# A change to a kernel

A Trainium2 kernel in Tile. Each change is traced through the code before it is run; then its result is given, and at the end why.

## The inputs

From the reference program:

~~~python
D_MODEL = 1024
BATCH = 1
SEQ = 2048
DEPTH = 2
CHUNK = 64
N_META = 16
EPS = 1e-6
N_EVEN = (DEPTH + 1) // 2
N_ODD = DEPTH // 2
CONV_W = 4
LRU_WIDTH = D_MODEL
LRU_BLOCKS = 4
LRU_BLOCK = LRU_WIDTH // LRU_BLOCKS
RG_LRU_C = 8.0
SSD_WIDTH = D_MODEL
SSD_HEAD_DIM = 64
SSD_HEADS = SSD_WIDTH // SSD_HEAD_DIM
SSD_GROUPS = 2
SSD_HPG = SSD_HEADS // SSD_GROUPS
SSD_STATE = 128
SSD_CHUNK = CHUNK
SSD_CONV_DIM = SSD_WIDTH + 2 * SSD_GROUPS * SSD_STATE
EVEN_SPLITS = (LRU_WIDTH, 2 * LRU_WIDTH, 2 * LRU_WIDTH + SSD_WIDTH,
               2 * LRU_WIDTH + SSD_WIDTH + SSD_CONV_DIM)
EVEN_IN = 2 * LRU_WIDTH + SSD_WIDTH + SSD_CONV_DIM + SSD_HEADS
EVEN_MIX = LRU_WIDTH + SSD_WIDTH
SB_HEADS = 16
SB_HEAD_DIM = D_MODEL // SB_HEADS
SB_WIDTH = SB_HEADS * SB_HEAD_DIM
SB_BLOCK = 128
ODD_IN = 4 * SB_WIDTH
kernel_name = 'hybrid_rglru_ssd_stickbreaking_meta'
~~~

The reference program's inputs, by name, type and shape:

~~~text
x: float32 [1, 2048, 1024]
meta: float32 [16, 1024]
even_norm: float32 [1, 1024]
even_w_in: float32 [1, 1024, 4624]
lru_conv_w: float32 [1, 4, 1024]
lru_conv_b: float32 [1, 1024]
lru_w_a: float32 [1, 4, 256, 256]
lru_b_a: float32 [1, 1024]
lru_w_x: float32 [1, 4, 256, 256]
lru_b_x: float32 [1, 1024]
lru_lambda: float32 [1, 1024]
ssd_conv_w: float32 [1, 4, 1536]
ssd_conv_b: float32 [1, 1536]
ssd_dt_bias: float32 [1, 16]
ssd_a_log: float32 [1, 16]
ssd_d: float32 [1, 16]
ssd_norm: float32 [1, 1024]
even_w_out: float32 [1, 2048, 1024]
odd_norm: float32 [1, 1024]
odd_w_in: float32 [1, 1024, 4096]
odd_w_out: float32 [1, 1024, 1024]
final_norm: float32 [1024]
~~~

## The kernel

This version passes the check below. Parts that the changes do not touch are left out, as marked.

~~~python
from contextlib import ExitStack
import concourse.bass as bass
import concourse.tile as tile
from concourse import mybir
from concourse.masks import make_identity
from concourse._compat import with_exitstack
F32 = mybir.dt.float32
F32R = mybir.dt.float32r
F16 = mybir.dt.float16
I32 = mybir.dt.int32
AF = mybir.ActivationFunctionType
ALU = mybir.AluOpType
# ... lines 13 to 15 left out
P = 128
D = 1024
KT = 8
NM = 16
SEQ = 2048
L = NM + SEQ
# ... lines 22 to 33 left out
DMA_T = 0.65
EVAC = 400.0
WPRI = 60.0
D_OFF = 0.0
D_MM = 0.0
D_TWO = 4
# ... lines 40 to 45 stand in the diff
U0R = 2.9
PH = -10.0
U_RK = 1.7
# ... lines 49 to 51 left out
B_OPS = 3
B_BUF = {}
B_TR = 2
TILES = [(0, NM)] + [(NM + P * i, P) for i in range(SEQ // P)]
NT = len(TILES)
# ... lines 57 to 62 left out
class Op:
    __slots__ = ("eng", "dur", "fn", "prio", "lat", "deps", "succ", "nd", "allocs", "bufs", "fin", "ready", "seq", "rank")
class Planner:
    XLAT = 0.2
    MARGIN = 0.25
    def __init__(self, bufs, alloc, fixed):
        self.nb, self.alloc, self.fixed, self.ops = bufs, alloc, fixed, []
    def buf(self, tag, form=None, rank=None):
        return Buf(tag, form, rank)
    def op(self, eng, dur, fn, r=(), w=(), deps=(), prio=0.0, lat=0.0, rank=None):
        o = Op()
        o.eng, o.dur, o.fn, o.prio, o.lat = eng, dur, fn, prio, lat
        o.rank = prio if rank is None else rank
        o.succ, o.allocs, o.bufs, o.fin, o.ready, o.seq = [], [], [], None, 0.0, len(self.ops)
        ds = set(deps)
        for lst, wr in ((r, False), (w, True)):
            for b in lst:
                b, key = b if isinstance(b, tuple) else (b, None)
                if b not in o.bufs:
                    o.bufs.append(b)
                    b.users.append(o)
                    if b.first is None:
                        b.first = o
                        if b.tag is not None:
                            o.allocs.append(b)
                    elif b.tag is not None:
                        ds.add(b.first)
                st = b.state.setdefault(key, [None, []])
                if wr:
                    if st[0] is not None:
                        ds.add(st[0])
                    ds.update(st[1])
                    st[0], st[1] = o, []
                else:
                    if st[0] is not None:
                        ds.add(st[0])
                    st[1].append(o)
        ds.discard(o)
        o.deps = ds
        o.nd = len(ds)
        for x in ds:
            x.succ.append(o)
        self.ops.append(o)
        return o
    def run(self):
        engs = sorted({o.eng for o in self.ops})
# ... lines 109 to 112 left out
        for o in self.ops:
            for b in o.bufs:
                b.left = len(b.users)
            if o.nd == 0:
                avail[o.eng].append(o)
# ... lines 118 to 140 left out
        while done < len(self.ops):
# ... lines 142 to 168 left out
            for x in o.succ:
                x.nd -= 1
                d = 0.0 if x.eng == e and not o.lat else (self.MARGIN if x.eng == "T" else self.XLAT)
                x.ready = max(x.ready, o.fin + d)
                if x.nd == 0:
                    avail[x.eng].append(x)
        self.total = max(clk.values())
@with_exitstack
def trunk_kernel(ctx: ExitStack, tc: tile.TileContext, a: dict, out: bass.AP, stop=None):
    nc = tc.nc
    V, S, G, T = nc.vector, nc.scalar, nc.gpsimd, nc.tensor
    def pool(name, bufs=1, side="left", space=None, stack=None):
        kw = dict(name=name, bufs=bufs, reuse_waits="tile")
        if space is not None:
            kw["space"] = space
        if side == "right":
            kw["side"] = "right"
        return (stack or ctx).enter_context(tc.tile_pool(**kw))
# ... lines 187 to 195 left out
    ya_d = dram.tile([2, P, KT, L], F16, name="ya_d")
    xbc_d = dram.tile([P, 12, L], F32, name="xbc_d")
    z_d = dram.tile([L, D], F32, name="z_d")
    ac_d = dram.tile([HEADS, NT, P], F32, name="ac_d")
    h1_d = dram.tile([L, D], F32, name="h1_d")
# ... lines 201 to 210 left out
    uh = slab.tile([P, KT, L], F16, name="uh")
    ul = slab.tile([P, KT, L], F16, name="ul")
    def rows(t):
        t0, n = TILES[t]
        return meta if t == 0 else x[0, t0 - NM:t0 - NM + n, :]
    def pow2_floor(dst, src):
        V.tensor_scalar(out=dst, in0=src, scalar1=1e-30, scalar2=None, op0=ALU.max)
        V.tensor_scalar(out=dst.bitcast(I32), in0=dst.bitcast(I32), scalar1=EXP_MASK,
                        scalar2=None, op0=ALU.bitwise_and)
    def rstd_of(ss, n, width, k=1.0):
        r = small.tile([P, 1], F32, name="rstd")
        V.tensor_scalar(out=r[:n], in0=ss[:n], scalar1=1.0 / (width * k * k),
# ... lines 223 to 230 left out
        V.reciprocal(out=s, in_=p2)
        V.tensor_scalar(out=s, in0=s, scalar1=16384.0, scalar2=None, op0=ALU.mult)
        c = small.tile([P, 1], F32, name="wc", bufs=8)
        V.tensor_scalar(out=c, in0=p2, scalar1=2.0 ** -24, scalar2=None, op0=ALU.mult)
        return s, c
    class WPrep:
        def __init__(self, wp, ps_pool, g, width, groups):
            self.wp, self.ps, self.g, self.width = wp, ps_pool, g, width
            self.groups, self.raws, self.ready = groups, {}, {}
        def load(self, i):
            if i >= len(self.groups):
# ... lines 242 to 248 stand in the diff
            if i >= len(self.groups):
                return
            raw, n = self.raws[i]
# ... lines 252 to 258 left out
        def split(self, i):
            if i >= len(self.groups):
                return
            raw, n = self.raws.pop(i)
            s, c = self.ready[i]
            hi = self.wp.tile([P, KT, self.width], F16, name="whi", bufs=2)
            lo = self.wp.tile([P, KT, self.width], F16, name="wlo", bufs=2)
            S.activation(out=hi[:, :, :n], in_=raw[:, :, :n], func=AF.Copy, scale=s)
            V.scalar_tensor_tensor(out=lo[:, :, :n], in0=raw[:, :, :n], scalar=s, in1=hi[:, :, :n],
                                   op0=ALU.mult, op1=ALU.subtract)
            self.ready[i] = hi, lo, c
        def take(self, i):
            return self.ready.pop(i)
    def mm3(ps, lhs, rhs, nk, start=True, stop=True):
# ... lines 273 to 301 left out
    def split_transposed(src, n, hi, lo, k0, c0, ps_pool):
        tr = ps_pool.tile([P, 4, P], F32, name="tr", bufs=2)
        for k in range(4):
            T.transpose(tr[:, k, :n], src[:n, k * P:(k + 1) * P], ident[:n, :n])
        S.activation(out=hi[:, k0:k0 + 4, c0:c0 + n], in_=tr[:, :, :n], func=AF.Copy)
        V.tensor_tensor(out=lo[:, k0:k0 + 4, c0:c0 + n], in0=tr[:, :, :n],
                        in1=hi[:, k0:k0 + 4, c0:c0 + n], op=ALU.subtract)
    def normalise(src, n, junk):
        ss = small.tile([P, 1], F32, name="ss")
        S.activation(out=junk[:n], in_=src[:n], func=AF.Square, accum_out=ss[:n])
        r = rstd_of(ss, n, D, 1024.0)
        V.tensor_scalar(out=src[:n], in0=src[:n], scalar1=r[:n], scalar2=None, op0=ALU.mult)
    groups = [w_in0[:, 0:256], w_in0[:, 4608:4624], w_in0[:, 1024:1280]]
    for j in range(1, 4):
        groups.append(w_in0[:, 256 * j:256 * j + 256])
        groups.append(w_in0[:, 1024 + 256 * j:1280 + 256 * j])
    for j in range(6):
        groups.append(w_in0[:, 3072 + 256 * j:3328 + 256 * j])
    for j in range(4):
        groups.append(w_in0[:, 2048 + 256 * j:2304 + 256 * j])
    sB = ExitStack()
# ... lines 323 to 333 left out
    wp = pool("wp", stack=sA)
    psA = pool("psA", bufs=1, space=PSUM, stack=sA)
    prep = WPrep(wp, psA, gain[:, :, 0:1], 256, groups)
    prep_load, prep_scale, prep_split = prep.load, prep.scale, prep.split
    ready = prep.ready
    def feature_chunk(hi, lo, h, c0, n):
        ps = psA.tile([P, 512], F32, name="acc", bufs=4)
        mm3(ps[:, :n],
            (lambda k: hi[:, k, h * P:(h + 1) * P], lambda k: lo[:, k, h * P:(h + 1) * P]),
# ... lines 343 to 346 left out
        S.activation(out=xin[:, 3:3 + n], in_=ps[:, :n], func=AF.Copy, scale=cvec)
# ... lines 348 to 352 left out
        S.activation(out=dst[:, c0:c0 + n], in_=ps[:, :n], func=AF.Identity, scale=wlast, bias=bv)
# ... lines 354 to 358 left out
    lxp = pool("lxp", side="right", stack=sl)
    class XBlock:
        def __init__(self, gi, j):
            self.hi, self.lo, c = ready.pop(gi)
            self.c, self.j, self.xp, self.lx, self.wl = c, j, [None, None], [], []
            for h in range(2):
                wl = small.tile([P, 1], F32, name="wlx", bufs=4)
                V.tensor_scalar(out=wl, in0=prm[:, 2 * j + h, 3:4], scalar1=c, scalar2=None, op0=ALU.mult)
                self.wl.append(wl)
                self.lx.append(lxp.tile([P, L], F32, name="lx", bufs=2))
        def chunk(self, h, c0, n):
            kt = 2 * self.j + h
            ps = feature_chunk(self.hi, self.lo, h, c0, n)
            self.xp[h] = conv_block(lxp, ps, c0, n, self.c, prm[:, kt, 0:3], prm[:, kt, 4:5], self.wl[h],
                                    self.xp[h], self.lx[h])
    def gate_weights(pl, j, i, par=None):
        nm = ("lru_w_a", "lru_w_x")[i]
        t = {}
        def load():
            t["raw"] = lxp.tile([P, 2, 256], F32, name="graw", bufs=1)
# ... lines 379 to 385 left out
        steps = [("SP", 0.65, load, 3.0), ("S", 0.5, high, 0.0), ("V", 0.6, low, 0.0)]
        for eng, dur, fn, lat in steps:
            if pl is None:
                fn()
            else:
                pl.op(eng, dur, fn, w=[(par, "gate")], prio=55, lat=lat)
        return t
    CH0 = [(0, 400), (400, 384), (784, 384), (1168, 384), (1552, 512)]
    with ExitStack() as s0:
        p0 = pool("p0", bufs=3, side="right", stack=s0)
        p01 = pool("p01", bufs=1, side="right", stack=s0)
# ... lines 397 to 403 stand in the diff
                         lambda b: spec[b.tag][2].tile(spec[b.tag][0], spec[b.tag][1], name=b.tag, bufs=spec[b.tag][3]),
                         ("xt", "wraw", "whi", "wlo", "lx", "acc", "xin"))
            gn, pr, pq = sp.buf("gn"), sp.buf("pr"), sp.buf("pq")
# ... lines 407 to 411 left out
            for i, nm in enumerate(("even_norm", "odd_norm")):
                sp.op("S", 0.65, lambda i=i, nm=nm: S.dma_start(out=gn.t[i:i + 1], in_=a[nm]), w=[(gn, i)],
                      prio=-10, lat=2.2)
            for i, src in enumerate((a["lru_conv_w"][0], None, None, None, a["lru_conv_b"], a["lru_b_a"],
                                     a["lru_b_x"], a["lru_lambda"], a["ssd_norm"])):
                if src is not None:
                    sp.op("G", 1.0, lambda i=i, src=src: G.dma_start(out=pr.t[i:i + src.shape[0]], in_=src),
                          w=[(pr, i)], prio=8 + i, lat=2.2)
            sp.op("G", 1.0, lambda: G.dma_start(out=pq.t[0:4], in_=a["ssd_conv_w"][0]), w=[(pq, 0)], prio=20, lat=2.2)
            sp.op("G", 1.0, lambda: G.dma_start(out=pq.t[4:5], in_=a["ssd_conv_b"]), w=[(pq, 1)], prio=20, lat=2.2)
# ... lines 422 to 428 left out
                sp.op("V", 0.15, lambda: V.tensor_copy(out=dst, in_=tv()), r=[ps], w=[(par, key)], prio=prio)
# ... lines 430 to 432 left out
            def wgroup(i, cols, prio, tiles=None, eng="V"):
                src = groups[i]
                n = cols.stop - cols.start
                raw, hi, lo = tiles if tiles else [sp.buf(x) for x in ("wraw", "whi", "wlo")]
# ... lines 437 to 440 left out
                def load():
                    nc.sync.dma_start(out=sl_(raw), in_=src[:, cols].rearrange("(k p) c -> p k c", p=P))
                def fg():
                    (V if eng == "V" else G).tensor_tensor(out=sl_(raw), in0=sl_(raw), in1=prep.g.to_broadcast([P, KT, n]),
# ... lines 445 to 454 left out
                def fl():
                    V.scalar_tensor_tensor(out=sl_(lo), in0=sl_(raw), scalar=st["s"], in1=sl_(hi),
                                           op0=ALU.mult, op1=ALU.subtract)
                key = cols.start
                sp.op("SP", 0.65, load, w=[(raw, key)], prio=prio - 8, lat=3.0 + k8 * 0.0006)
# ... lines 460 to 464 left out
                o = sp.op("V", vt(k8), fl, r=[(raw, key), (hi, key)], w=[(lo, key)], deps=[o], prio=prio)
                return raw, hi, lo, st, o
            raw0, hi0, lo0, st0, e0 = wgroup(0, slice(0, P), 2)
            _, _, _, st1, e1 = wgroup(0, slice(P, 256), 12, (raw0, hi0, lo0))
            sts, ends = (st0, st1), (e0, e1)
            lxb = [sp.buf("lx") for _ in range(2)]
# ... lines 471 to 477 left out
            def tile_ops(t):
                t0, n = TILES[t]
# ... lines 480 to 498 left out
                for k0 in (0, 4):
                    tr = sp.buf("tr")
# ... lines 501 to 510 left out
                    sp.op("V", vt(4 * n), fl, r=[tr, (u_b, (t, k0, 0))], w=[(u_b, (t, k0, 1))], prio=pr_)
            def chunk_ops(ci):
                c0, n = CH0[ci]
                ts_ = [t for t in range(NT) if TILES[t][0] < c0 + n and TILES[t][0] + TILES[t][1] > c0]
                for h in range(2):
                    pr_ = 3.2 * ts_[-1] + 2 + 4 * h
                    ps, xin, lx_ = sp.buf("acc"), sp.buf("xin"), lxb[h]
# ... lines 518 to 555 left out
            for t in range(NT):
                def fd(t=t):
                    t0, n = TILES[t]
                    mm3(dtv()[:n, t, :],
                        (lambda k: uh[:, k, t0:t0 + n], lambda k: ul[:, k, t0:t0 + n]),
# ... lines 561 to 563 left out
            for i, (dst, nm) in enumerate(((db, "ssd_dt_bias"), (al, "ssd_a_log"), (dsk, "ssd_d"))):
                sp.op("SP", 0.65, lambda dst=dst, nm=nm: nc.sync.dma_start(out=dst, in_=a[nm].to_broadcast([P, HEADS])),
                      w=[(par, nm)], prio=30, lat=2.2)
# ... lines 567 to 580 left out
                V.tensor_scalar(out=psp, in0=psp, scalar1=8.0, scalar2=None, op0=ALU.mult)
                V.tensor_scalar(out=ysc[:, KT:], in0=prm[:, :, 8], scalar1=1.0 / 1024.0, scalar2=None, op0=ALU.mult)
            o = sp.op("V", 0.2, fx, r=[(par, "p")], prio=30)
# ... lines 584 to 599 stand in the diff
            if bg:
                bg.pop(0)()
    def dt_values(p):
# ... lines 603 to 605 left out
        for r0, ts_, w in ((NM, slice(0, 1), small_), (P, slice(1, NT), large)):
# ... lines 607 to 621 left out
        V.tensor_copy(out=actf, in_=cps)
        S.activation(out=eac.rearrange("p t h -> p (t h)"), in_=actf, func=AF.Exp)
        S.activation(out=ela.rearrange("p t h -> p (t h)"), in_=lps, func=AF.Exp)
        dsf = dst_.rearrange("p t h -> p (t h)")
        V.tensor_tensor(out=dsf, in0=lps, in1=actf, op=ALU.subtract)
        S.activation(out=dsf, in_=dsf, func=AF.Exp)
        V.tensor_tensor(out=dsf, in0=dsf, in1=dtt.rearrange("p t h -> p (t h)"), op=ALU.mult)
# ... lines 629 to 637 left out
    with sl:
        lr = pool("lr", bufs=1, side="right", stack=sl)
        for j in range(4):
            if j == 0:
                lx = lx0
            else:
                xb0 = XBlock(gi, j)
                lx = xb0.lx
                for h in range(2):
                    for ci, (c0, n) in enumerate(CHUNKS):
                        xb0.chunk(h, c0, n)
                        if h == 0 and ci == 2:
                            prep_scale(gi + 1)
                            prep_split(gi + 1)
                            prep_load(gi + 2)
                gi += 1
            gw = gsets if j == 0 else [gate_weights(None, j, i) for i in range(2)]
            R = [lr.tile([P, L], F32, name="R", bufs=2) for _ in range(2)]
            I = [lr.tile([P, L], F32, name="I", bufs=2) for _ in range(2)]
            H = [lr.tile([P, L], F32, name="H", bufs=2) for _ in range(2)]
            for ci, (c0, n) in enumerate(CHUNKS):
# ... lines 659 to 664 stand in the diff
                    S.activation(out=xh[:, h, :n], in_=lx[h][:, c0:c0 + n], func=AF.Copy)
                    V.tensor_tensor(out=xl[:, h, :n], in0=lx[h][:, c0:c0 + n],
                                    in1=xh[:, h, :n].bitcast(F32), op=ALU.subtract)
                for h in range(2):
                    kt = 2 * j + h
                    for w, dst, bi in ((gw[0], R, 5), (gw[1], I, 6)):
                        ps = psA.tile([P, 512], F32, name="acc", bufs=4)
# ... lines 672 to 678 left out
            hi, lo, c = ready.pop(gi)
# ... lines 680 to 701 left out
            for h in range(2):
                for _ in chain(h, 2 * j + h, R, I, H):
                    pass
            for h in range(2):
                kt = 2 * j + h
                for ci, (c0, n) in enumerate(CHUNKS):
                    ps = feature_chunk(hi, lo, h, c0, n)
# ... lines 709 to 711 left out
                    if h == 0 and ci == 2:
                        prep_scale(gi + 1)
                        prep_split(gi + 1)
                        prep_load(gi + 2)
# ... lines 716 to 723 left out
                y16 = I[h].bitcast(F16)
                yh, yl = y16[:, 0:L], y16[:, L:2 * L]
                S.activation(out=yh, in_=H[h], func=AF.Copy, scale=s)
                V.scalar_tensor_tensor(out=yl, in0=H[h], scalar=s, in1=yh, op0=ALU.mult, op1=ALU.subtract)
                G.dma_start(out=ya_d[0, :, kt, :], in_=yh)
# ... lines 729 to 734 stand in the diff
        for j in range(6):
            hi, lo, c = ready.pop(gi)
            for h in range(2):
# ... lines 738 to 740 left out
                cv = xb.tile([P, L], F32, name="cv", bufs=2)
                xp = None
                for ci, (c0, n) in enumerate(CHUNKS):
                    ps = feature_chunk(hi, lo, h, c0, n)
                    xp = conv_block(xb, ps, c0, n, c, scv[:, b, 0:3], scv[:, b, 4:5], wl, xp, cv)
                    if h == 0 and ci == 2:
                        prep_scale(gi + 1)
                        prep_split(gi + 1)
                        prep_load(gi + 2)
# ... lines 750 to 753 left out
        def ssd_scales():
            m4 = xb.tile([P, 4], F32, name="m4")
# ... lines 756 to 760 left out
            r4 = xb.tile([4, 1], F32, name="r4")
            V.tensor_reduce(out=r4, in_=ps, op=ALU.max, axis=AX.X)
            dg = xb.tile([4, 4], F32, name="dg")
# ... lines 764 to 766 left out
            mb = xb.tile([P, 4], F32, name="mb")
            V.tensor_copy(out=mb, in_=pb_)
            v = xb.tile([P, 3], F32, name="v3")
# ... lines 770 to 772 left out
            p3 = xb.tile([P, 3], F32, name="p3")
            pow2_floor(p3, v)
            k3 = xb.tile([P, 3], F32, name="k3")
# ... lines 776 to 780 left out
            for d in (dtt, dst_):
                V.tensor_scalar(out=d, in0=d, scalar1=k3[:, 2:3], scalar2=None, op0=ALU.mult)
        woh = wo.tile([P, 16, D], F16, name="woh")
# ... lines 784 to 790 stand in the diff
        wst = const.tile([P, 16], F32, name="wst")
        woc = const.tile([P, 1], F32, name="woc")
        def wo_scale():
# ... lines 794 to 798 left out
            pow2_floor(p2, ps)
            s = small.tile([P, 1], F32, name="ws")
            V.reciprocal(out=s, in_=p2)
# ... lines 802 to 808 stand in the diff
                                   op0=ALU.mult, op1=ALU.subtract)
        bg.extend([lambda k=k: wo_pass1(k) for k in range(16)])
        bg.append(wo_scale)
        bg.append(ssd_scales)
        bg.extend([lambda k=k: wo_pass2(k) for k in range(16)])
        for j in range(4):
            hi, lo, c = ready.pop(gi)
            for t in range(NT):
                t0, n = TILES[t]
                ps = psA.tile([P, 512], F32, name="acc", bufs=4)
                mm3(ps[:n, :256],
                    (lambda k: uh[:, k, t0:t0 + n], lambda k: ul[:, k, t0:t0 + n]),
                    (lambda k: hi[:, k, :], lambda k: lo[:, k, :]), KT)
                zt = xb.tile([P, 256], F32, name="zt", bufs=3)
                S.activation(out=zt[:n], in_=ps[:n, :256], func=AF.Silu, scale=c[:n])
                G.dma_start(out=z_d[t0:t0 + n, 256 * j:256 * j + 256], in_=zt[:n])
                if t == 8:
                    prep_scale(gi + 1)
                    prep_split(gi + 1)
                    prep_load(gi + 2)
# ... lines 829 to 831 left out
            step()
    sA.close()
    wg = []
# ... lines 835 to 841 stand in the diff
        for x, raw in enumerate(raws):
            ks = slice(kn * x, kn * x + kn)
            def load(raw=raw, ks=ks):
                nc.sync.dma_start(out=raw.t, in_=src[:, ks])
            def fg(raw=raw, ks=ks):
                G.tensor_tensor(out=raw.t, in0=raw.t, in1=gain[:, ks, 1:2].to_broadcast([P, kn, P]), op=ALU.mult)
            def amax(raw=raw, x=x):
                if x == 0:
                    st["m"] = small.tile([P, 1], F32, name="wm")
                    V.tensor_reduce(out=st["m"], in_=raw.t, op=ALU.max, axis=AX.XY, apply_absolute_value=True)
                else:
                    m = small.tile([P, 1], F32, name="wm")
                    V.tensor_reduce(out=m, in_=raw.t, op=ALU.max, axis=AX.XY, apply_absolute_value=True)
                    V.tensor_tensor(out=st["m"], in0=st["m"], in1=m, op=ALU.max)
            def fh(raw=raw, ks=ks):
                S.activation(out=hi.t[:, ks], in_=raw.t, func=AF.Copy, scale=st["s"])
# ... lines 858 to 864 stand in the diff
        def sm():
            T.matmul(ps.t[:, 0:1], ones, st["m"], start=True, stop=True)
        def sc_():
            st["s"], st["c"] = wscale(ps.t[:, 0:1])
        o2 = pl.op("T", 0.1, sm, w=[ps], deps=[o1], prio=prio - 4 - wpri)
        o3 = pl.op("V", 0.9, sc_, r=[ps], prio=prio - 4 - wpri)
        for x, raw in enumerate(raws):
            fh, fl = st[x]
            pl.op("S", 1.04 / len(raws), fh, r=[raw], w=[hi], deps=[o3], prio=prio - 3 - wpri)
            o4 = pl.op("V", 1.2 / len(raws), fl, r=[raw, hi], w=[lo], deps=[o3], prio=prio - 3 - wpri)
        return st, o4
    wp1 = pool("wp1")
    early = []
    with ExitStack() as sb:
        pb = pool("pb", bufs=1, stack=sb)
# ... lines 880 to 893 stand in the diff
        V.tensor_copy(out=sel, in_=ident[:, 0:32])
        for i in range(1, 4):
            V.tensor_tensor(out=sel, in0=sel, in1=ident[:, 32 * i:32 * i + 32], op=ALU.add)
        st_b = [bp.buf(None) for _ in range(2)]
# ... lines 898 to 902 left out
        def st_(n, ap=0, sb_=True):
            return n * 0.000833 + 0.1 * ap + (0.1 if sb_ else 0.06)
        def vt_(n, ap=0):
            return n * 0.00104 + 0.07 + 0.06 * ap
# ... lines 907 to 910 left out
        def state_tile(t):
            t0, n = TILES[t]
            base = TB * t
            xc, gm, bt = [bp.buf(x, rank=t) for x in ("xc", "gm", "bt")]
            pl = base - 30
            bp.op("SP", 0.65, lambda: nc.sync.dma_start(out=xc.t[:, :, :n], in_=xbc_d[:, KT:, t0:t0 + n]),
                  w=[xc], prio=pl, lat=3.0)
            gps, bps = bp.buf("tr", rank=t), bp.buf("tr", rank=t)
            v2 = lambda b: b.t.rearrange("p (g c) -> p g c", c=P)
            def f_gps():
                for g in range(2):
                    T.matmul(v2(gps)[:n, g, :n], xc.t[:, g, :n], xc.t[:, 2 + g, :n], start=True, stop=True)
            def f_gm():
                V.scalar_tensor_tensor(out=gm.t[:n, :, :n], in0=v2(gps)[:n, 0:2, :n], scalar=ksc[:n, 0:1],
                                       in1=tri[:n, :n].unsqueeze(1).to_broadcast([n, 2, n]), op0=ALU.mult, op1=ALU.mult)
            def f_bps():
                for g in range(2):
                    T.transpose(v2(bps)[:n, g, :], xc.t[:, g, :n], ident)
# ... lines 929 to 933 left out
            bp.op("T", 0.44, f_gps, r=[xc], w=[gps], prio=base)
            bp.op("V", vt_(256, 1), f_gm, r=[gps], w=[gm], prio=base)
            bp.op("T", 0.22, f_bps, r=[xc], w=[bps], prio=base + 1)
            bp.op("S", st_(256, 1), f_bh, r=[bps], w=[(bt, 0)], prio=base + 4)
            bp.op("V", vt_(256, 1), f_bl, r=[bps, (bt, 0)], w=[(bt, 1)], prio=base + 4)
            return [state_group(t, g, xc, gm, bt) for g in range(2)]
        def state_group(t, g, xc, gm, bt):
            t0, n = TILES[t]
            rk = t + 0.5 * g
            base = TB * rk
            pl = base - 30
# ... lines 945 to 951 stand in the diff
                    out=acr[q].t[:n, :, :n],
                    in_=ac_d[8 * g + 4 * q:8 * g + 4 * q + 4, t, :n].unsqueeze(0).to_broadcast([n, 4, n])),
# ... lines 954 to 960 stand in the diff
                    T.transpose(xps.t[:n, k * P:(k + 1) * P], xx.t[:, k, :n], ident)
            bp.op("T", 0.44, f_x, r=[xx], w=[xps], prio=base)
            bp.op("S", st_(512, sb_=False), lambda: S.activation(out=X.t[:n], in_=xps.t[:n], func=AF.Copy),
                  r=[xps], w=[X], prio=base)
            for q in range(2):
                ac, m = acr[q], m16[q]
                def f_s(ac=ac, q=q):
                    for e in range(4):
                        hh = 8 * g + 4 * q + e
                        V.tensor_scalar(out=ac.t[:n, e, :n], in0=ac.t[:n, e, :n], scalar1=act[:n, t, hh:hh + 1],
                                        scalar2=0.0, op0=ALU.subtract, op1=ALU.min)
                def f_e(ac=ac):
                    S.activation(out=ac.t[:n, :, :n], in_=ac.t[:n, :, :n], func=AF.Exp)
                def f_m(ac=ac):
                    V.tensor_tensor(out=ac.t[:n, :, :n], in0=ac.t[:n, :, :n],
                                    in1=gm.t[:n, g, :n].unsqueeze(1).to_broadcast([n, 4, n]), op=ALU.mult)
                def f_h(ac=ac, m=m):
# ... lines 978 to 988 stand in the diff
                xs.append(dst)
                def f_m(xf=xf, val=val):
                    G.tensor_tensor(out=v3(xf.t[:n]), in0=v3(X.t[:n]), in1=bc(val[:, t, hs], n, 8), op=ALU.mult)
                def f_h(xf=xf, dst=dst):
                    S.activation(out=dst.t[:n, 0], in_=xf.t[:n], func=AF.Copy)
                def f_l(xf=xf, dst=dst):
                    V.tensor_tensor(out=dst.t[:n, 1], in0=xf.t[:n], in1=dst.t[:n, 0], op=ALU.subtract)
                bp.op("G", gt_(512), f_m, r=[X], w=[xf], prio=base + 2 + q)
                bp.op("S", st_(512), f_h, r=[xf], w=[(dst, 0)], prio=base + 2 + q)
                bp.op("V", vt_(512), f_l, r=[xf, (dst, 0)], w=[(dst, 1)], prio=base + 2 + q)
# ... lines 999 to 1001 left out
            yo, yd, dsp = [B("sac") if t or i else None for i in range(3)]
            rk_y = rk if t else Y0R + 0.1 * g
            xo, hl, yb = [bp.buf(x, rank=rk_y) for x in ("xf" if t else None, "hl", "yb" if t else "yb0")]
            pg = base + 6
            py = pg if t else pg + Y0P
            def f_yo():
                T.matmul(yo.t[:n], xc.t[:, 2 + g, :n], st, start=True, stop=True)
            def f_yd():
                for e in range(8):
                    m = m16[e // 4].t
# ... lines 1012 to 1031 left out
            def f_y4():
                V.tensor_tensor(out=X.t[:n], in0=X.t[:n], in1=sz.t[:n], op=ALU.mult)
            def f_sq():
                s["ss"] = pb.tile([P, 1], F32, name="ssb", bufs=4)
                S.activation(out=hl.t[:n, 0:512], in_=X.t[:n], func=AF.Square, accum_out=s["ss"][:n])
            def f_r():
                r = s["r"] = pb.tile([P, 1], F32, name="rstdb", bufs=4)
# ... lines 1039 to 1042 left out
            if t:
                bp.op("T", 0.86, f_yo, r=[xc, st_b[g]], w=[yo], prio=py)
                bp.op("G", gt_(512), f_st, w=[st_b[g]], prio=pg)
                bp.op("V", vt_(512), f_y1, r=[yo], w=[xo], prio=py)
            bp.op("T", 0.7, f_yd, r=[(xd, 0), (xd, 1)] + [(m16[x], y) for x in (0, 1) for y in (0, 1)], w=[yd], prio=pg)
            bp.op("T", 0.65, f_dsp, r=[(bt, 0), (bt, 1), (xe, 0), (xe, 1)], w=[dsp], prio=pg + 1)
            bp.op("V", vt_(512, 1), f_sa, r=[dsp], w=[st_b[g]], prio=pg)
            bp.op("V", vt_(512, 1), f_y2, r=[yd], w=[X], prio=pg)
            if t:
                bp.op("V", vt_(512), f_y3, r=[xo], w=[X], prio=py)
            bp.op("V", vt_(512), f_y4, r=[sz], w=[X], prio=py)
            bp.op("S", st_(512) + 0.1, f_sq, r=[X], w=[(hl, 0)], prio=py)
# ... lines 1055 to 1057 left out
                bp.op("V", 0.4, lambda: V.tensor_scalar(out=X.t[:n], in0=X.t[:n], scalar1=s["r"][:n], scalar2=None,
                                                        op0=ALU.mult), deps=[o], w=[X], prio=py)
# ... lines 1060 to 1066 left out
            bp.op("V", vt_(512, 1), lambda: V.scalar_tensor_tensor(
                out=hv()[:, 1], in0=X.t, scalar=s["r"], in1=hv()[:, 0], op0=ALU.mult, op1=ALU.subtract),
                r=[X, (hl, 0)], w=[(hl, 1)], deps=[o], prio=py)
# ... lines 1070 to 1072 left out
        def narrow(src, keys, nk, dst, key, out_, prio, rank):
            n = NM
            tr = bp.buf("tr", rank=rank)
# ... lines 1076 to 1082 left out
            bp.op("V", 0.3, lambda: V.tensor_tensor(out=out_(1)[:, :, 0:n], in0=tv(), in1=out_(0)[:, :, 0:n],
                                                    op=ALU.subtract), r=[tr], w=[(dst, key)], prio=prio)
        def out_tile(t, ys):
            t0, n = TILES[t]
# ... lines 1087 to 1089 left out
            if n < P:
                ya, ya0 = bp.buf(None), da.rearrange("p t h -> p (t h)").bitcast(F16)[:, 0:512].rearrange(
                    "p (s k c) -> p s k c", s=2, k=KT)
                bp.op("V", 0.1, lambda: V.memset(ya0, 0.0), w=[(ya, 0), (ya, 1)], prio=base - 60)
            else:
                ya = bp.buf("ya", rank=rk)
# ... lines 1096 to 1106 left out
            for hf in range(2):
                hs = slice(512 * hf, 512 * hf + 512)
                ps = bp.buf("ops" if t else "sac", rank=rk)
                if n < P:
# ... lines 1111 to 1121 left out
                    def f_s(xf=xf, sp_=sp_):
# ... lines 1123 to 1157 left out
                bp.op("V", 0.66, lambda: V.tensor_scalar(out=h.t[:n], in0=h.t[:n], scalar1=s["r"][:n], scalar2=None,
                                                         op0=ALU.mult), deps=[o], w=H2, prio=pr)
                narrow(h, H2, KT, u_b, "n", lambda i: (uh, ul)[i], pr, U0R)
                return
            def f_h():
                S.activation(out=hl[0].t, in_=h.t, func=AF.Copy, scale=s["r"])
            def f_l():
# ... lines 1165 to 1173 left out
        raws = [bp.buf("xx", rank=NT) for _ in range(4)]
        for i in range(2):
            ps, hi, lo = [bp.buf(x, rank=NT) for x in ("tr", "whi", "wlo")]
            st_w = w1prep(bp, i, raws[2 * i:2 * i + 2], ps, hi, lo, TB * NT + 10 * i, 0)[0]
            early.append((hi, lo, st_w))
        bp.run()
        early = [(hi.t, lo.t, st_w) for hi, lo, st_w in early]
    sB.close()
    if stop == "B":
        for nm, t in (("ya", ya_d), ("xbc", xbc_d), ("z", z_d), ("h1", h1_d), ("ac", ac_d)):
# ... lines 1184 to 1189 left out
    pc = pool("pc", stack=sc)
    qc = pool("qc", space=PSUM, stack=sc)
# ... lines 1192 to 1194 left out
    V.tensor_copy(out=onehot[:, 384:512], in_=ident)
    um = pc.tile([P, 2, KT, 32], F16, name="um")
    for i, u in enumerate((uh, ul)):
        G.tensor_copy(out=um[:, i].rearrange("p k (o n) -> p k o n", o=2),
                      in_=u[:, :, 0:NM].rearrange("p k (o n) -> p k o n", o=1).to_broadcast([P, KT, 2, NM]))
    hmask = pc.tile([32, P], F16, name="hmask")
    G.memset(hmask, 1.0)
    G.affine_select(out=hmask[:, 0:64], in_=hmask[:, 0:64], pattern=[[0, 64]], compare_op=ALU.is_ge, fill=0.0,
                    base=NM - 1, channel_multiplier=-1)
    G.affine_select(out=hmask[:, 64:P], in_=hmask[:, 64:P], pattern=[[0, 64]], compare_op=ALU.is_ge, fill=0.0,
                    base=-NM, channel_multiplier=1)
    inj = pc.tile([P, 2, 8, NM + 1], F32, name="inj")
# ... lines 1207 to 1210 left out
    SP = "SP"
    BUFS = dict(zp=2, op=1, acc=3, wt=2, e=2, wm=2, em=2, hm=1, tm=1, vz=2, hl=2, tb=3, og=1, stl=2,
                qt=4, kk=2, vv=2, sg=4, wraw=2, whi=2, wlo=2, carry=3, uh=1, ul=1)
    SHAPE = dict(zp=([P, 2, 512], F32, qc), op=([P, 512], F32, qc), acc=([P, 512], F32, qc),
                 wt=([P, 2, 512], F32, pc), e=([P, 2, 513], F32, pc), wm=([P, 8, NM], F32, pc),
                 em=([P, 8, NM + 1], F32, pc), hm=([P, 512], F16, pc),
                 tm=([P, 4, P], F16, pc), vz=([P, P], F16, pc), hl=([P, 2048], F16, pc), tb=([P, 2, 2, 4, 256], F16, pc),
                 og=([P, 512], F32, pc), stl=([P, 512], F16, pc),
                 qt=([P, 3, 512], F16, pc), kk=([P, 2, L], F16, pc), vv=([P, 2, NT, P], F16, pc),
                 sg=([P, 512], F32, pc), wraw=([P, KT, P], F32, pc), whi=([P, KT, P], F16, wp1),
                 wlo=([P, KT, P], F16, wp1), carry=([P, 8], F32, pc), uh=(None, None, slab), ul=(None, None, slab))
    FIXED = ("kk", "vv", "qt", "sg", "wraw", "whi", "wlo", "carry", "wt", "op", "hl", "tb", "e", "em", "wm", "hm", "tm", "vz")
    def alloc(b):
        if b.pre is not None:
            return b.pre
        shape, dt, pl = SHAPE[b.tag]
        if b.form is not None:
            name, shape, dt = b.form
            return pl.tile(shape, dt, name=name, tag=b.tag, bufs=BUFS[b.tag])
        return pl.tile(shape, dt, name=b.tag, bufs=BUFS[b.tag])
    sd = Planner(BUFS, alloc, FIXED)
# ... lines 1232 to 1240 left out
    def wprep(i, prio):
        hi, lo = sd.buf("whi"), sd.buf("wlo")
        if i < len(early):
# ... lines 1244 to 1250 stand in the diff
            def f(s0=s0):
                mm3(ps.t[:, :n], (lambda k: lw[0](s0 + k), lambda k: lw[1](s0 + k)),
                    (lambda k: rw[0](s0 + k), lambda k: rw[1](s0 + k)), 2,
# ... lines 1254 to 1256 left out
    def build_proj(p):
        d = pairs[p] = {"q": {}, "g": {}, "kk": sd.buf("kk"), "vv": sd.buf("vv")}
        base = TP * (p - 1) + PROJ_OFF + (LAST_OFF if p == 7 else 0.0)
        pos = lambda x: base + x * PROJ_STRETCH
        whs = [wprep(4 * p + i, pos(21.5 * i)) for i in range(4)]
        def chunk(hi, lo, c0, n, prio):
            ps = sd.buf("acc")
            mm_slices(ps, (lambda k: hi.t[:, k, :], lambda k: lo.t[:, k, :]),
                      (lambda k: uh[:, k, c0:c0 + n], lambda k: ul[:, k, c0:c0 + n]), None, n, prio,
                      [hi, lo, slab_b], KT)
# ... lines 1267 to 1277 left out
        hi, lo, st, _ = whs[0]
        for ci, (c0, n) in enumerate(CHUNKS):
            pr = pos(4.3 * ci)
            ps = chunk(hi, lo, c0, n, pr)
# ... lines 1282 to 1286 left out
            sd.op(SP, 2 * DMA_T, fd, r=[l], w=[(kk, ci)], prio=pr + 5 - EVAC, lat=2.5)
# ... lines 1288 to 1290 left out
        for gix, tg in enumerate(VGROUPS):
            pr = pos(21.5 + 4.6 * gix)
            ps = sd.buf("acc")
            for ti, t in enumerate(tg):
                def f(ti=ti, t=t, ps=ps):
                    t0, n = TILES[t]
# ... lines 1297 to 1300 left out
                    mm3(ps.t[:n, P * ti:P * ti + P],
                        (lambda k: uh[:, k, t0:t0 + n], lambda k: ul[:, k, t0:t0 + n]),
# ... lines 1303 to 1320 left out
        hi3, lo3, cq, _ = whs[2]
# ... lines 1322 to 1339 left out
        hi4, lo4, cg, _ = whs[3]
# ... lines 1341 to 1352 left out
    def build_attn(p):
# ... lines 1354 to 1362 left out
        base = TP * p
# ... lines 1364 to 1522 left out
        for ui, u in enumerate(units):
            t0 = start[ui]
# ... lines 1525 to 1538 left out
    def build_out():
        base = TP * 8 + D_OFF
# ... lines 1541 to 1543 left out
        slots = [(w1r, 0), (w1r, 1)] + [(sd.buf("wraw", ("w1s", [P, 1, D], F32)), 0) for _ in range(6)]
        for k, (b, o) in enumerate(slots):
            def load(k=k, b=b, o=o):
# ... lines 1547 to 1647 left out
~~~

## The check

Each version is built for the chip and then run in the instruction-level simulator with its race detector on. The run must end, and the outputs must be finite and agree with the reference within bounds. A version can fail by a data race, a semaphore race, a deadlock, NaN or inf, wrong values, a read of memory that it has not written, or a refusal by the build. The simulator fills memory that was never written with NaN and refuses most reads of bytes that still belong to an earlier tile. Tile gives a tile its slot at its first write; tiles of one tag take their slots in the order in which the code first writes them, while other ready work may be reordered; a deadlock over slots is found when the kernel is built. The race detector takes semaphore waits and drains, with what follows from them, as order. Queue order serves between TensorE's matmuls and transposes, except in the row-tile case below; on another engine it does not order a compute instruction's write after an earlier compute instruction's read, whatever the distance. It also counts as data races, when nothing orders them, two engines on one PSUM bank and 32-partition quadrant, reads included; two matmuls from different row tiles of one tiling mode into one bank and quadrant; and two Pool instructions in which different Q7 cores both read or both write the same 16 partitions, the cores being counted from each operand's start partition. A wait on an engine's compute instruction covers its earlier compute instructions. Most reads of SBUF or PSUM bytes last written under another tensor's name are refused, padding included.

## Change 1, to the kernel above

~~~diff
--- before.py
+++ after.py
@@ -40,6 +40,7 @@
 G0_AT = 1
 TB = 26.5
 T0 = 30.0
+C_LAT = 10.0
 Y0P = 20.0
 Y0R = 1.2
 O0R = 1.65
@@ -242,7 +243,7 @@
                 return
             src = self.groups[i]
             n = src.shape[1]
-            raw = self.wp.tile([P, KT, self.width], F32, name="wraw", bufs=2)
+            raw = self.wp.tile([P, KT, self.width], F32, name="wraw", bufs=1)
             nc.sync.dma_start(out=raw[:, :, :n], in_=src.rearrange("(k p) c -> p k c", p=P))
             self.raws[i] = raw, n
         def scale(self, i, eng=None):
@@ -397,7 +398,7 @@
         with tc.manual_schedule():
             spec = dict(xt=([P, D], F32, p0, 6), jk=([P, D], F16, p0, 2), tr=([P, 4, P], F32, psA, 2),
                         acc=([P, 512], F32, psA, 4), misc=([P, 12, 9], F32, psA, 1), dps=([P, NT * HEADS], F32, psA, 1),
-                        wraw=([P, KT, 256], F32, wp, 2), whi=([P, KT, 256], F16, wp, 2),
+                        wraw=([P, KT, 256], F32, wp, 1), whi=([P, KT, 256], F16, wp, 2),
                         wlo=([P, KT, 256], F16, wp, 2), xin=([P, 515], F32, lxp, 3), lx=([P, L], F32, lxp, 2),
                         gn=([2, D], F32, p01, 1), pr=([9, D], F32, p01, 1), pq=([5, 1536], F32, p01, 1))
             sp = Planner({k: v[3] for k, v in spec.items()},
@@ -584,16 +585,12 @@
             o = sp.op("S", 0.2, middle, deps=[o], prio=30)
             sp.op("V", 2.0, fy, deps=[o], prio=35)
             gsets = [gate_weights(sp, 0, i, par) for i in range(2)]
-            raws = []
-            for i in (2, 3):
-                raw = sp.buf("wraw")
-                raws.append(raw)
-                sp.op("SP", 0.65, lambda i=i, raw=raw: nc.sync.dma_start(
-                    out=raw.t, in_=groups[i].rearrange("(k p) c -> p k c", p=P)), w=[raw], prio=60 + i, lat=4.0)
+            raw2 = sp.buf("wraw")
+            sp.op("SP", 0.65, lambda: nc.sync.dma_start(
+                out=raw2.t, in_=groups[2].rearrange("(k p) c -> p k c", p=P)), w=[raw2], prio=62, lat=4.0)
             sp.run()
         lx0 = [b.t for b in lxb]
-        for i in (2, 3):
-            prep.raws[i] = raws[i - 2].t, 256
+        prep.raws[2] = raw2.t, 256
     bg = []
     def step(n=1):
         for _ in range(n):
@@ -659,6 +656,7 @@
                 if j == 0 and ci == G0_AT:
                     prep_scale(2)
                     prep_split(2)
+                    prep_load(3)
                 xh = lr.tile([P, 2, CW], F32R, name="xh", bufs=2)
                 xl = lr.tile([P, 2, CW], F32R, name="xl", bufs=2)
                 for h in range(2):
@@ -729,6 +727,7 @@
                 G.dma_start(out=ya_d[1, :, kt, :], in_=yl)
             gi += 1
     wo = pool("wo", side="right", stack=sB)
+    pbe = pool("pbe", side="right", stack=sB)
     with ExitStack() as sx:
         xb = pool("xb", bufs=1, stack=sx)
         cmx = xb.tile([P, 12], F32, name="cmx")
@@ -784,7 +783,7 @@
         wol = wo.tile([P, 16, D], F16, name="wol")
         wmx = small.tile([P, 16], F32, name="wmx")
         def wo_pass1(k):
-            wr = xb.tile([P, D], F32, name="wr", bufs=3)
+            wr = xb.tile([P, D], F32, name="wr", bufs=2)
             nc.sync.dma_start(out=wr, in_=w_out0[k * P:(k + 1) * P, :])
             V.tensor_scalar(out=wr, in0=wr, scalar1=ysc[:, k:k + 1], scalar2=None, op0=ALU.mult)
             V.tensor_reduce(out=wmx[:, k:k + 1], in_=wr, op=ALU.max, axis=AX.X, apply_absolute_value=True)
@@ -802,7 +801,7 @@
             V.tensor_scalar(out=wst, in0=ysc, scalar1=s, scalar2=16384.0, op0=ALU.mult, op1=ALU.mult)
             V.tensor_scalar(out=woc, in0=p2, scalar1=1.0 / 16384.0, scalar2=None, op0=ALU.mult)
         def wo_pass2(k):
-            wr = xb.tile([P, D], F32, name="wr", bufs=3)
+            wr = xb.tile([P, D], F32, name="wr", bufs=2)
             nc.sync.dma_start(out=wr, in_=w_out0[k * P:(k + 1) * P, :])
             S.activation(out=woh[:, k, :], in_=wr, func=AF.Copy, scale=wst[:, k:k + 1])
             V.scalar_tensor_tensor(out=wol[:, k, :], in0=wr, scalar=wst[:, k:k + 1], in1=woh[:, k, :],
@@ -835,7 +834,7 @@
     for p in range(8):
         for i in (1, 2, 0, 3):
             wg.append(w_in1[:, D * i + P * p:D * i + P * p + P])
-    def w1prep(pl, i, raws, ps, hi, lo, prio, wpri):
+    def w1prep(pl, i, raws, ps, hi, lo, prio, wpri, lat=4.0):
         st = {}
         kn = KT // len(raws)
         src = wg[i].rearrange("(k p) c -> p k c", p=P)
@@ -858,7 +857,7 @@
             def fl(raw=raw, ks=ks):
                 V.scalar_tensor_tensor(out=lo.t[:, ks], in0=raw.t, scalar=st["s"], in1=hi.t[:, ks], op0=ALU.mult,
                                        op1=ALU.subtract)
-            pl.op("SP", DMA_T - 0.1, load, w=[raw], prio=prio - 12, lat=4.0)
+            pl.op("SP", DMA_T - 0.1, load, w=[raw], prio=prio - 12, lat=lat)
             pl.op("G", 2.3 / len(raws), fg, w=[raw], prio=prio - 8 - wpri)
             o1 = pl.op("V", 1.14 / len(raws), amax, r=[raw], deps=[o1] if x else [], prio=prio - 6 - wpri)
             st[x] = fh, fl
@@ -880,14 +879,14 @@
         qb = pool("qb", bufs=1, space=PSUM, stack=sb)
         sb.enter_context(tc.manual_schedule())
         BB = dict(xx=2, xc=1, acr=3, m16=3, sz=2, ya=1, h=1, gm=1, bt=1, X=3, xf=2, xde=2, yb=2, hl=2,
-                  ops=B_OPS, tr=B_TR, sac=8 - B_OPS - B_TR, whi=2, wlo=2, yb0=2)
+                  ops=B_OPS, tr=B_TR, sac=8 - B_OPS - B_TR, whi=2, wlo=2, yb0=2, acr0=2, m0=2)
         BB.update(B_BUF)
-        BS = dict(yb0=([P, 2, 4, 32], F16), whi=([P, KT, P], F16), wlo=([P, KT, P], F16), xx=([P, 4, P], F32), xc=([P, 4, P], F32),
+        BS = dict(acr0=([P, 4, NM], F32), m0=([P, 2, 4, NM], F16), yb0=([P, 2, 4, 32], F16), whi=([P, KT, P], F16), wlo=([P, KT, P], F16), xx=([P, 4, P], F32), xc=([P, 4, P], F32),
                   acr=([P, 4, P], F32), m16=([P, 2, 4, P], F16), sz=([P, 512], F32), ya=([P, 2, KT, P], F16),
                   h=([P, D], F32), gm=([P, 2, P], F32), bt=([P, 2, 2, P], F16), X=([P, 512], F32), xf=([P, 512], F32),
                   xde=([P, 2, 512], F16), yb=([P, 2, 4, P], F16), hl=([P, 1024], F16), ops=([P, 512], F32),
                   tr=([P, 512], F32), sac=([P, 512], F32))
-        bp = Planner(BB, lambda b: dict(ops=qb, tr=qb, sac=qb, whi=wp1, wlo=wp1).get(b.tag, pb).tile(
+        bp = Planner(BB, lambda b: dict(ops=qb, tr=qb, sac=qb, whi=wp1, wlo=wp1, xc=pbe, xx=pbe, ya=pbe, acr0=pbe, m0=pbe).get(b.tag, pb).tile(
             BS[b.tag][0], BS[b.tag][1], name=b.tag, bufs=BB[b.tag]), tuple(BB))
         stt = [pb.tile([P, 512], F32, name="st%d" % g) for g in range(2)]
         sel = pb.tile([P, 32], F32, name="sel")
@@ -945,7 +944,8 @@
             gs, hs, st = slice(512 * g, 512 * g + 512), slice(8 * g, 8 * g + 8), stt[g]
             B = lambda x: bp.buf(x, rank=rk)
             xx, sz, X = B("xx"), B("sz"), B("X")
-            acr, m16 = [B("acr") for _ in range(2)], [B("m16") for _ in range(2)]
+            acr, m16 = [[B(x if t else y) for _ in range(2)] for x, y in (("acr", "acr0"), ("m16", "m0"))]
+            n4 = 4 * n
             s = {}
             for q in range(2):
                 bp.op("SP", 0.65, lambda q=q: nc.sync.dma_start(
@@ -954,7 +954,7 @@
                     w=[acr[q]], prio=pl + 1 + q, lat=3.0)
             bp.op("SP", 0.65, lambda: nc.sync.dma_start(out=xx.t[:, :, :n], in_=xbc_d[:, 4 * g:4 * g + 4, t0:t0 + n]),
                   w=[xx], prio=pl, lat=3.0)
-            bp.op("SP", 0.65, lambda: nc.sync.dma_start(out=sz.t[:n], in_=z_d[t0:t0 + n, gs]), w=[sz], prio=pl + 8, lat=3.0)
+            bp.op("SP", 0.65, lambda: nc.sync.dma_start(out=sz.t[:n], in_=z_d[t0:t0 + n, gs]), w=[sz], prio=pl + (8 if t else 40), lat=3.0)
             xps = B("tr")
             def f_x():
                 for k in range(4):
@@ -978,11 +978,11 @@
                     S.activation(out=m.t[:n, 0, :, :n], in_=ac.t[:n, :, :n], func=AF.Copy)
                 def f_l(ac=ac, m=m):
                     V.tensor_tensor(out=m.t[:n, 1, :, :n], in0=ac.t[:n, :, :n], in1=m.t[:n, 0, :, :n], op=ALU.subtract)
-                bp.op("V", 0.8, f_s, w=[ac], prio=base - 4 + q)
-                bp.op("S", st_(512), f_e, w=[ac], prio=base - 3 + q)
-                bp.op("V", vt_(512), f_m, r=[gm], w=[ac], prio=base + 1 + q)
-                bp.op("S", st_(512), f_h, r=[ac], w=[(m, 0)], prio=base + 1 + q)
-                bp.op("V", vt_(512), f_l, r=[ac, (m, 0)], w=[(m, 1)], prio=base + 1 + q)
+                bp.op("V", 0.8 if t else 0.56, f_s, w=[ac], prio=base - 4 + q)
+                bp.op("S", st_(n4), f_e, w=[ac], prio=base - 3 + q)
+                bp.op("V", vt_(n4), f_m, r=[gm], w=[ac], prio=base + 1 + q)
+                bp.op("S", st_(n4), f_h, r=[ac], w=[(m, 0)], prio=base + 1 + q)
+                bp.op("V", vt_(n4), f_l, r=[ac, (m, 0)], w=[(m, 1)], prio=base + 1 + q)
             xs = []
             for q, val in enumerate((dtt, dst_)):
                 xf, dst = B("xf"), B("xde")
@@ -1244,7 +1244,7 @@
             hi.pre, lo.pre, st = early[i]
             o = sd.op("G", 0.0, lambda: None, w=[hi, lo], prio=-1e6 + i)
             return hi, lo, st, o
-        st, o = w1prep(sd, i, [sd.buf("wraw")], sd.buf("acc"), hi, lo, prio, WPRI)
+        st, o = w1prep(sd, i, [sd.buf("wraw")], sd.buf("acc"), hi, lo, prio, WPRI, 4.0 if i > 3 else C_LAT)
         return hi, lo, st, o
     def mm_slices(ps, lw, rw, kts, n, prio, r, total):
         for s0 in range(0, total, 2):
~~~

### Trace

1. Hunks in order.
 - `C_LAT = 10.0` is a new constant.
 - `WPrep.load` and `spec` take tag `wraw` of pool `wp` from 2 slots to 1.
 - The tail of the first planner loads only group 2 (`raw2`) and registers `prep.raws[2]`.
 - `prep_load(3)` is added at j == 0, ci == 1.
 - Pool `pbe` opens on the right, in `sB`, after `wo`.
 - `wr` goes from 3 slots to 2 in both passes.
 - `w1prep` gains `lat`.
 - The phase B planner gains tags `acr0` and `m0`. `xc`, `xx`, `ya`, `acr0` and `m0` move to `pbe`.
 - Tile 0 uses `acr0`/`m0`. Its `sz` load gets a later priority, and some duration estimates change.
 - The call in `wprep` passes 4.0 or `C_LAT`.

2. `wraw` in the first planner. Group 0 has one buffer written in two halves (`wgroup(0, slice(0, P), 2)`, then the second half with the same tiles). Group 1's call is in left-out lines. `raw2` has load priority 62.
 - Can one slot close a cycle? Group 0's halves read `raw0`, `hi0` and `lo0`. Nothing printed makes them read the dt group, so `raw0` can retire before the next `wraw` is written.
 - If group 1 came after `raw2` in the order, `raw2` would be given up while still wanted. Group 2's load already stood at priority 62 with two slots, and there a group 1 ranked behind groups 2 and 3 would have displaced group 2's bytes in the same way. The order 0, 1, 2 therefore follows unless group 1 sat exactly between priorities 62 and 63. Its priority is not printed.

3. Is `raw2.t` alive afterwards? The planner counts one user, the DMA, and later planner requests for `wraw` are none. The next tile of the tag is the one in `prep_load(3)`. Tile's release of `raw2` depends on all accessors, and `prep_scale(2)` and `prep_split(2)` are issued before that load.

4. The single-slot chain by hand.
 - j = 0, ci = 1: scale(2), split(2) with `raw, n = self.raws.pop(i)`, then load(3) takes the slot once the Scalar and Vector reads of `raw` are done.
 - The feature loop with gi = 2, h = 0, ci = 2: scale(3), split(3), load(4).
 - j = 1: `XBlock(3, 1)`, then scale(4), split(4), load(5).
 - A middle trip, first group of the six-block loop: gi = 9, giving scale(10), split(10), load(11).
 - Groups number 3 + 6 + 6 + 4 = 19. At gi = 18, split(19) and load(20) return at `if i >= len(self.groups)`. At gi = 17, split(18) runs and load(19) returns.
 - Every load follows the split of its predecessor, so at most one raw is live. Group 3 is loaded at ci = 1 and first read in the later feature loop; `self.raws[3]` exists by then. No missing key, no cycle.

5. `whi`/`wlo` still have two slots. split(2) needs a third pair after groups 0 and 1, and group 0's pair was last read in the first planner. That sequence is the old one; the edit moves no split.

6. Leftover names: the old `raws` list fed only `prep.raws`, and both uses are replaced. The phase B `raws` is assigned anew with `[bp.buf("xx", rank=NT) for _ in range(4)]`.

7. Pool `pbe`. The right-side pools of `sl` close with `with sl:` before `wo` opens. `pbe` then stacks on `wo`, and `sB.close()` pops `pbe` first. `xb`, `wp1` and `pb` are on the left, so stack order holds. `early` keeps `wp1` tiles, and scales in `small`, past the close; the `xx` raws in `pbe` have no later reader.

8. Space. `pbe`: xc 2048, xx 4096, ya 4096, acr0 2 x 256, m0 2 x 256, in all 11264 bytes. In the `xb` phase `wraw` frees 8192 and `wr` 4096, together 12288, so that phase shrinks by 1024.
 - Phase B grows by 1024. Printed parts: slab 66048, `wo` 65536, `wp1` 8192, `pb` without its [P, 1] tiles 50304 (acr 6144, m16 6144, sz 4096, h 4096, gm and bt 2048, X 6144, xf 4096, xde 4096, yb 4096, hl 4096, yb0 1024, st 4096, sel 128), `pbe` 11264: 201344 bytes.
 - About 208 KiB is usable, leaving about 11,500 for constants, the dt arrays and small tiles. Six arrays of 17 x 16 fp32 take 6528, three 128-wide fp32 constants 1536. The rest has declarations left out, so the total cannot be formed; it is close but not shown to exceed.

9. Early reads. The xc, xx and acr0 loads can now run while `xb` still lives. Does anything still order them behind the DMAs that write `xbc_d` and `ac_d`? Those are tiles of a DRAM pool, and Tile tracks read-after-write on tile accesses; the loads wait for completion semaphores. The Trainium skill's DMA page says a shared queue gives no such order, so the semaphore is the ordering, and it does not come from the SBUF slot. The old bytes on the right belonged to `lxp`/`lr` tiles, whose reuse Tile also waits for.

10. `acr0`/`m0` shapes. For t = 0, n = 16: the DMA writes `acr[q].t[:n, :, :n]` = [16, 4, 16] of a [P, 4, 16] tile. `f_s`, `f_e` and `f_m` touch the same range. `f_h` and `f_l` write `m.t[:n, 0 or 1, :, :n]` into [P, 2, 4, 16]. Dtypes are F32 and F16 as before. `f_yd` takes `m16[e // 4].t`; its slice is left out, but only 16 rows and columns were ever written for t = 0, so a wider read would have been refused already. The comprehension yields two acr, then two m buffers, matching the unpacking.

11. Slot order. Tile 0 makes four `acr0` at ranks 0, 0, 0.5, 0.5 over 2 slots. Group 1's load waits for group 0's `f_l`. Group 1's `f_h` waits for group 0's `f_yd`, which needs `xd`, `m0` and a `sac` bank, nothing of group 1. Tile 1 now starts the acr order itself, with three slots free. No cycle appears.

12. `sz` priority pl + 40 for t = 0. The buffers carry rank 0 and 0.5, so sz slot order is unchanged. The load has no input but `z_d`. Tile 1's `sz` waits for `f_y4` of tile 0, which needs `sz`, `X` and no `hl`; this closes.

13. `C_LAT` and the shorter durations only feed the planner's clock. Group indices 2 and 3 get 10.0; 0 and 1 return earlier through `early`. The third planner's `wraw`, `whi` and `wlo` are in `FIXED`. The `acc` of `w1prep` is first used at `sm`, after its loads, so a later load holds no bank.

14. `wr` with 2 slots: each pass function writes and finishes reading one `wr` before the next is asked for, so at most one is needed.

15. Weighing. No step found a fault. The remaining doubts are the phase B byte total (1024 more, little room) and group 1's unprinted priority. The riskiest new access is the DMA of group 3 into the only `wraw` slot; it closes with `prep_load(3)` standing after `prep_split(2)`. The forecast is that the version passes.

Verdict before the run: it passes the check (chance of passing: 83 in 100).

### Result

The version passed the check.

## Why change 1 passed

A near version deadlocked:

~~~text
DeadlockException: Deadlock detected!
Tile wraw_671 (needed by I-672, InstDMACopy from kernel.py::592) is waiting for a slot of tag 'wraw' (without tag= or offset=, a tile's tag is its name) of pool 'wp' (bufs=1); all of that tag's slots are held by wraw_553.
Tile whi_1459 (needed by I-1461, InstActivation from kernel.py::267) is waiting for a slot of tag 'whi' (without tag= or offset=, a tile's tag is its name) of pool 'wp' (bufs=2); all of that tag's slots are held by whi_252, whi_535.
[cut]
~~~

From that version to this one:

~~~diff
--- before.py
+++ after.py
@@ -586,14 +586,10 @@
             sp.op("V", 2.0, fy, deps=[o], prio=35)
             gsets = [gate_weights(sp, 0, i, par) for i in range(2)]
-            raws = []
-            for i in (2, 3):
-                raw = sp.buf("wraw")
-                raws.append(raw)
-                sp.op("SP", 0.65, lambda i=i, raw=raw: nc.sync.dma_start(
-                    out=raw.t, in_=groups[i].rearrange("(k p) c -> p k c", p=P)), w=[raw], prio=60 + i, lat=4.0)
+            raw2 = sp.buf("wraw")
+            sp.op("SP", 0.65, lambda: nc.sync.dma_start(
+                out=raw2.t, in_=groups[2].rearrange("(k p) c -> p k c", p=P)), w=[raw2], prio=62, lat=4.0)
             sp.run()
         lx0 = [b.t for b in lxb]
-        for i in (2, 3):
-            prep.raws[i] = raws[i - 2].t, 256
+        prep.raws[2] = raw2.t, 256
     bg = []
     def step(n=1):
@@ -661,4 +657,5 @@
                     prep_scale(2)
                     prep_split(2)
+                    prep_load(3)
                 xh = lr.tile([P, 2, CW], F32R, name="xh", bufs=2)
                 xl = lr.tile([P, 2, CW], F32R, name="xl", bufs=2)
~~~

The place most exposed is the only `wraw` slot of pool `wp`. Group 2's `raw2` is loaded in the first planner, but its last readers are in `prep_scale(2)` and `prep_split(2)`, issued later at `if j == 0 and ci == G0_AT:`. The next `wraw` is first written by `prep_load(3)`, which now stands after both, so the slot can be released without waiting on anything behind that load. Each later `prep_load(gi + 2)` likewise follows `prep_split(gi + 1)`.

The near version kept `for i in (2, 3):` in the planner. Its second DMA needed a `wraw` slot before group 2's readers had been issued. The message says wraw_671, needed by I-672, an InstDMACopy, waits with bufs=1 while wraw_553 holds the slot; likely these are groups 3 and 2. It also lists whi_1459, needed by an InstActivation and likely the `hi` of `prep_split(2)`, waiting on whi_252 and whi_535. The output is cut, so how the second wait links back is not shown.

The deciding rule is that a tile takes its slot at first write, in code order within a tag, and a slot is freed only after all accessors. The first half stands in the stated check; the second is how Tile releases a tile, as step 3 says. The message shows the resulting wait. The near version produced no program.

On a chip. No chip run of this version is shown, and a pass in the simulator leaves that open.

The trace in hindsight. The forecast was right. Step 4 decided it: every load follows the split of its predecessor, so one raw is live; step 3 gives the same order for groups 2 and 3. Step 2 is false where it says a late group 1 "would have displaced group 2's bytes": Tile does not displace a tile with readers still to come, it makes the new one wait, as the near message shows. Recounted, 11264, 50304 and 201344 bytes and 19 groups hold. Steps 2, 8 and 10 leaned on left-out lines: group 1's priority, the remaining declarations, and the slice in `f_yd`. The pass settles that the space fits and that group 1's load does not block the build. It does not give the free bytes.

To carry over. When a tag goes down to one slot, check for each prefetch that the code places the last reader of the previous tile before the next tile's first write, and move the prefetch's bookkeeping with it.
